# A change to a kernel

A Trainium2 kernel in Tile. Each change is traced through the code before it is run; then its result is given, and at the end why.

## The inputs

From the reference program:

~~~python
D_MODEL = 2048
BATCH = 1
SEQ = 256
DEPTH = 1
N_META = 16
Q_BLOCK = 128
HEAD_DIM = 128
FOX_HEADS = 6
FOX_W = FOX_HEADS * HEAD_DIM
DIFF_HEADS = 4
DIFF_QK = 64
DIFF_V = 128
DIFF_W = DIFF_HEADS * DIFF_V
CONV_CH = 768
CONV_WIDTH = 31
MIX_W = FOX_W + DIFF_W + CONV_CH
D_FF = 5632
FFN_CONV = 3
EPS = 1e-6
SUBLN_EPS = 1e-5
FOX_SCALE = HEAD_DIM ** -0.5
DIFF_SCALE = DIFF_QK ** -0.5
O_FQ = 0
O_FK = O_FQ + FOX_W
O_FV = O_FK + FOX_W
O_FF = O_FV + FOX_W
O_DQ = O_FF + FOX_HEADS
O_DK = O_DQ + DIFF_HEADS * 2 * DIFF_QK
O_DV = O_DK + DIFF_HEADS * 2 * DIFF_QK
O_CG = O_DV + DIFF_W
N_IN = O_CG + 2 * CONV_CH
kernel_name = "hymba_fox_conformer_diffattn_block"
_drawn_inputs = setup_inputs
def setup_inputs(seed: int = 0) -> dict:
    key = jax.random.key(seed)
    ks = jax.random.split(key, 24)
    f32 = jnp.float32
    def nrm(k, shape, scale):
        return jax.random.normal(k, shape, f32) * scale
    def gain(k, shape):
        return 1.0 + 0.05 * jax.random.normal(k, shape, f32)
    return {
        "x": nrm(ks[0], (BATCH, SEQ, D_MODEL), 1.0),
        "meta_tokens": nrm(ks[1], (N_META, D_MODEL), 1.0),
        "w_in": nrm(ks[2], (DEPTH, D_MODEL, N_IN), D_MODEL ** -0.5),
        "b_f": nrm(ks[3], (DEPTH, FOX_HEADS), 0.1),
        "lam_q1": nrm(ks[4], (DEPTH, DIFF_QK), 0.1),
        "lam_k1": nrm(ks[5], (DEPTH, DIFF_QK), 0.1),
        "lam_q2": nrm(ks[6], (DEPTH, DIFF_QK), 0.1),
        "lam_k2": nrm(ks[7], (DEPTH, DIFF_QK), 0.1),
        "g_sub": gain(ks[8], (DEPTH, DIFF_V)),
        "w_dw": nrm(ks[9], (DEPTH, CONV_WIDTH, CONV_CH), CONV_WIDTH ** -0.5),
        "b_dw": nrm(ks[10], (DEPTH, CONV_CH), 0.02),
        "ln_g": gain(ks[11], (DEPTH, CONV_CH)),
        "ln_b": nrm(ks[12], (DEPTH, CONV_CH), 0.02),
        "w_out": nrm(ks[13], (DEPTH, MIX_W, D_MODEL), MIX_W ** -0.5),
        "w_gate": nrm(ks[14], (DEPTH, D_MODEL, D_FF), D_MODEL ** -0.5),
        "w_up": nrm(ks[15], (DEPTH, D_MODEL, D_FF), D_MODEL ** -0.5),
        "w_ffn_conv": nrm(ks[16], (DEPTH, FFN_CONV, D_FF), FFN_CONV ** -0.5),
        "w_down": nrm(ks[17], (DEPTH, D_FF, D_MODEL), D_FF ** -0.5),
        "g_pre_mix": gain(ks[18], (DEPTH, D_MODEL)),
        "g_post_mix": gain(ks[19], (DEPTH, D_MODEL)),
        "g_pre_ffn": gain(ks[20], (DEPTH, D_MODEL)),
        "g_post_ffn": gain(ks[21], (DEPTH, D_MODEL)),
    }
def setup_inputs(seed=0):
    import zlib
    import numpy as np
    out = dict(_drawn_inputs(seed))
    spreads = {}
    factors = {'lam_k1': 3.619, 'lam_q2': 3.831, 'b_dw': 3.338, 'ln_b': 6.34}
    for name, (base, spread) in spreads.items():
        noise = np.random.default_rng([zlib.crc32(name.encode()), seed]).standard_normal(out[name].shape)
        drawn = base * np.exp(spread * noise) if base else spread * noise
        out[name] = __import__('jax').numpy.asarray(drawn.astype(out[name].dtype))
    for name, factor in factors.items():
        out[name] = (out[name] * factor).astype(out[name].dtype)
    return out
~~~

## The kernel

This version passes the check below. Parts that the changes do not touch are left out, as marked.

~~~python
from collections import deque
from contextlib import ExitStack
import concourse.bass as bass
import concourse.tile as tile
from concourse import mybir
from concourse.masks import make_identity
from concourse._compat import with_exitstack
F32 = mybir.dt.float32
F32R = mybir.dt.float32r
AF = mybir.ActivationFunctionType
ALU = mybir.AluOpType
AX = mybir.AxisListType
PSUM = bass.MemoryType.PSUM
DRAM = bass.MemoryType.DRAM
P = 128
D = 2048
NM = 16
SEQ = 256
T = NM + SEQ
Q0 = NM - 2
NQ = T - Q0
KT = D // P
FOXH, DIFFH = 6, 4
CW = 31
NC_ = 6
DFF = 5632
FT = DFF // P
EPS = 1e-6
SUBEPS = 1e-5
FOXS = 128 ** -0.5
DIFFS = 64 ** -0.5
LAM_INIT = 0.2
NEG = -1e30
O_FQ, O_FK, O_FV, O_FF = 0, 768, 1536, 2304
O_DQ = 2310
O_DK, O_DV, O_CG = O_DQ + 512, O_DQ + 1024, O_DQ + 1536
KORD = [10, 11, 12, 13, 14, 15, 6, 7, 8, 9, 0, 1, 2, 3, 4, 5]
V_G0, V_G1, V_G2, V_BDW, V_LNG, V_LNB, V_GSUB, V_FC, V_DW, V_BF = 0, 16, 32, 48, 54, 60, 66, 67, 199, 385
NV = 386
NSLOT = 128
def in_groups():
    t = lambda o, i: list(range(o + i * P, o + (i + 1) * P))
    a, g = (lambda i: ("a", i, t(O_CG, i))), (lambda i: ("g", i, t(O_CG + 768, i)))
    dq, dk, dv = (lambda i: ("dq", i, t(O_DQ, i))), (lambda i: ("dk", i, t(O_DK, i))), (lambda i: ("dv", i, t(O_DV, i)))
    q, k, v = (lambda i: ("q", i, t(O_FQ, i))), (lambda i: ("k", i, t(O_FK, i))), (lambda i: ("v", i, t(O_FV, i)))
    f = ("f", 0, list(range(O_FF, O_FF + 6)))
    return [
        [a(0), a(1), g(0), g(1)],
        [a(2), a(3), g(2), g(3)],
        [a(4), a(5), g(4), g(5)],
        [f, dq(0), dk(0), dv(0), dq(1)],
        [dk(1), dv(1), dq(2), dk(2)],
        [dv(2), dq(3), dk(3), dv(3)],
        [k(0), q(0), v(0), k(1)],
        [q(1), v(1), k(2), q(2)],
        [v(2), k(3), q(3), v(3)],
        [k(4), q(4), v(4), k(5)],
        [q(5), v(5)],
    ]
@with_exitstack
def hymba_kernel(ctx, tc, ins, out):
    nc = tc.nc
    const = ctx.enter_context(tc.tile_pool(name="const", bufs=1))
    big = ctx.enter_context(tc.tile_pool(name="big", bufs=NSLOT))
    wraw = ctx.enter_context(tc.tile_pool(name="wraw", bufs=3))
    whl = ctx.enter_context(tc.tile_pool(name="whl", bufs=4))
    psum = ctx.enter_context(tc.tile_pool(name="psum", bufs=8, space=PSUM))
    dpool = ctx.enter_context(tc.tile_pool(name="dram", bufs=1, space=DRAM))
    cnt = [0]
    def slot(n=T, dt=F32, p=P):
        cnt[0] += 1
        return big.tile([p, n], dt, tag="s", name=f"s{cnt[0]}")
    vec = const.tile([P, NV], F32, name="vec")
    nc.sync.dma_start(out=vec[:, 0:V_G1], in_=ins["vecs"][:, 0:V_G1])
    nc.gpsimd.dma_start(out=vec[:, V_G1:NV], in_=ins["vecs"][:, V_G1:NV])
    lamv = const.tile([P, 256], F32, name="lamv")
    nc.gpsimd.dma_start(out=lamv, in_=ins["lamv"].partition_broadcast(P))
    ident = const.tile([P, P], F32, name="ident")
    make_identity(nc, ident)
    ones = const.tile([P, P], F32, name="ones")
    nc.vector.memset(ones, 1.0)
    mhalf = const.tile([P, 4], F32, name="mhalf")
    nc.vector.memset(mhalf, -0.5)
    mask = const.tile([P, 416], F32, name="mask")
# ... lines 85 to 89 left out
    maskm = const.tile([2, NM], F32, name="maskm")
# ... lines 91 to 93 left out
    def col(base, i, n=P):
        return vec[0:n, base + i:base + i + 1]
    gs = const.tile([P, 1], F32, name="gs")
    nc.vector.tensor_scalar(out=gs, in0=vec[:, V_GSUB:V_GSUB + 1], scalar1=1.0 - LAM_INIT, scalar2=None, op0=ALU.mult)
    def rsqrt(out_t, in_t, n, d, eps, w):
        v = const.tile([P, 4], F32, name=f"var{cnt[0]}", tag="var", bufs=4)
        cnt[0] += 1
        nc.vector.tensor_scalar(out=v[0:n, 0:w], in0=in_t, scalar1=1.0 / d, scalar2=eps, op0=ALU.mult, op1=ALU.add)
        nc.gpsimd.tensor_tensor(out=out_t, in0=v[0:n, 0:w], in1=mhalf[0:n, 0:w], op=ALU.pow)
    def bcast(ps, r, segs):
        for (c, n, o) in segs:
            dg = const.tile([P, P], F32, name=f"dg{cnt[0]}", tag="dg", bufs=2)
            cnt[0] += 1
            nc.vector.tensor_scalar(out=dg[0:n, 0:n], in0=ident[0:n, 0:n], scalar1=r[0:n, c:c + 1], scalar2=None, op0=ALU.mult)
            nc.tensor.matmul(out=ps[:, o:o + n], lhsT=ones[0:n, :], rhs=dg[0:n, 0:n], start=True, stop=True)
    def token_rstd(s, d, eps, segs=((0, 2, 2), (2, P, 0), (2 + P, P, 1)), r=None):
        ps = bank()
        v = const.tile([P, 4], F32, name=f"rv{cnt[0]}", tag="rv", bufs=2)
        nc.vector.memset(v, 1.0)
        for o, n, c in segs:
            nc.tensor.matmul(out=ps[0:n, 2 * c:2 * c + 1], lhsT=s[:, o:o + n], rhs=ones[:, 0:1], start=True, stop=True)
            nc.vector.tensor_scalar(out=v[0:n, c:c + 1], in0=ps[0:n, 2 * c:2 * c + 1], scalar1=1.0 / d, scalar2=eps, op0=ALU.mult, op1=ALU.add)
        if r is None:
            r = const.tile([P, 4], F32, name=f"rt{cnt[0]}", tag="rt", bufs=2)
        nc.gpsimd.tensor_tensor(out=r, in0=v, in1=mhalf, op=ALU.pow)
        pb = bank()
        bcast(pb, r, [(c, n, o) for o, n, c in segs if not (o == Q0 and n == 2)])
        return pb
    def bank():
        cnt[0] += 1
        return psum.tile([P, 512], F32, tag="b", name=f"b{cnt[0]}")
    stream = []
    for gi, g in enumerate(in_groups()):
        ncol = sum(len(x[2]) for x in g)
# ... lines 128 to 142 left out
    def load(i):
        if i >= len(stream) or i in raws:
            return
        src, ncol, nk = stream[i]
        r = wraw.tile([P, nk * ncol], F32, tag="raw", name=f"raw{i}")
        nc.sync.dma_start(out=r, in_=src)
        raws[i] = r
    def split(i):
# ... lines 151 to 155 left out
        for h in range(2):
            hw = nk * ncol // 2
            hi = whl.tile([P, hw], F32R, tag="hi", name=f"hi{i}_{h}")
            lo = whl.tile([P, hw], F32R, tag="lo", name=f"lo{i}_{h}")
# ... lines 160 to 164 left out
    def chunk():
        i = pos[0]
        pos[0] += 1
        load(i)
        load(i + 1)
        load(i + 2)
        split(i)
        split(i + 1)
        res = splits.pop(i)
        return [(res[k // 2][0][:, k % 2, :], res[k // 2][1][:, k % 2, :]) for k in range(4)]
    bgs = [deque(), deque()]
    def pump(q, budget):
        while budget > 0 and bgs[q]:
            try:
                budget -= next(bgs[q][0]) or 0.0
            except StopIteration:
                bgs[q].popleft()
    def flush():
        pump(0, 1e9)
        pump(1, 1e9)
    def mm3(ps, wh, wl, xh, xl, first, last):
        nc.tensor.matmul(out=ps, lhsT=wh, rhs=xh, start=first, stop=False)
        nc.tensor.matmul(out=ps, lhsT=wh, rhs=xl, start=False, stop=False)
        nc.tensor.matmul(out=ps, lhsT=wl, rhs=xh, start=False, stop=last)
    wk = ctx.enter_context(tc.tile_pool(name="wk", bufs=2))
    xh, xl = [None] * KT, [None] * KT
    ssx = const.tile([P, T], F32, name="ssx")
    xs = [None] * KT
    def load_x(k):
        xs[k] = slot(T)
        nc.sync.dma_start(out=xs[k], in_=ins["xT"][k])
    def prep_x(k):
        xh[k], xl[k] = slot(T, F32R), slot(T, F32R)
        nc.scalar.mul(out=xh[k], in_=xs[k], mul=col(V_G0, k))
        nc.vector.scalar_tensor_tensor(out=xl[k], in0=xs[k], scalar=col(V_G0, k), in1=xh[k].bitcast(F32),
                                       op0=ALU.mult, op1=ALU.subtract)
    def square_x(k):
        if k == 0:
            nc.scalar.activation(out=ssx, in_=xs[k], func=AF.Square)
        else:
            nc.scalar.activation(out=xs[k], in_=xs[k], func=AF.Square)
            nc.vector.tensor_tensor(out=ssx, in0=ssx, in1=xs[k], op=ALU.add)
    raws[0] = wraw.tile([P, 4 * stream[0][1]], F32, tag="raw", name="raw0")
    res = []
    for h in range(2):
        res.append([whl.tile([P, 2 * 512], F32R, tag=t, name=f"{t}0_{h}").rearrange("p (k n) -> p k n", n=512) for t in ("hi", "lo")])
# ... lines 211 to 215 left out
        w, (hi, lo) = raws[0][:, k * 512:(k + 1) * 512], (t[:, k % 2, :] for t in res[k // 2])
        nc.scalar.copy(out=hi, in_=w)
        nc.vector.tensor_tensor(out=lo, in0=w, in1=hi.bitcast(F32), op=ALU.subtract)
    r0 = const.tile([P, 4], F32, name="r0")
    R0 = const.tile([P, T], F32, name="R0")
    r0f = const.tile([P, 4], F32, name="r0f")
    r0d = const.tile([P, 4], F32, name="r0d")
    def stats0():
        ps = token_rstd(ssx, float(D), EPS, ((Q0, 2, 3), (NM, P, 0), (NM + P, P, 1), (0, NM, 2)), r0)
        nc.scalar.copy(out=R0, in_=ps[:, 0:T])
        nc.vector.tensor_scalar(out=r0f, in0=r0, scalar1=FOXS, scalar2=None, op0=ALU.mult)
        nc.vector.tensor_scalar(out=r0d, in0=r0, scalar1=DIFFS, scalar2=None, op0=ALU.mult)
    nlam = const.tile([P, 1], F32, name="nlam")
    def lam():
        pr = const.tile([P, 2, 64], F32, name="lampr")
        l4 = lamv.rearrange("p (a b) -> p a b", b=64)
        nc.vector.tensor_tensor(out=pr, in0=l4[:, 0:2], in1=l4[:, 2:4], op=ALU.mult)
        sm = const.tile([P, 2], F32, name="lamsm")
        nc.vector.tensor_reduce(out=sm, in_=pr, op=ALU.add, axis=AX.X)
        ex = const.tile([P, 2], F32, name="lamex")
        nc.scalar.activation(out=ex, in_=sm, func=AF.Exp)
        df = const.tile([P, 1], F32, name="lamdf")
        nc.vector.tensor_tensor(out=df, in0=ex[:, 1:2], in1=ex[:, 0:1], op=ALU.subtract)
        nc.vector.tensor_scalar(out=nlam, in0=df, scalar1=LAM_INIT, scalar2=None, op0=ALU.subtract)
    yh, yl = [None] * KT, [None] * KT
    evs = {}
    ckb, cqA, cqM = [], const.tile([P, 2, 6], F32, name="cqA"), const.tile([2, 6], F32, name="cqM")
    def forget(ps):
        z = slot(T, p=6)
        nc.vector.tensor_tensor(out=z, in0=ps[0:6, 0:T], in1=R0[0:6], op=ALU.mult)
        bf = vec[0:6, V_BF:V_BF + 1]
        az = slot(T, p=6)
        nc.scalar.activation(out=az, in_=z, func=AF.Abs, bias=bf)
        nc.scalar.activation(out=az, in_=az, func=AF.Exp, scale=-1.0)
        nc.scalar.activation(out=az, in_=az, func=AF.Ln, bias=ones[0:6, 0:1])
        nc.vector.tensor_scalar(out=z, in0=z, scalar1=bf, scalar2=0.0, op0=ALU.add, op1=ALU.min)
        nc.vector.tensor_tensor(out=z, in0=z, in1=az, op=ALU.subtract)
        one6 = slot(T, p=6)
        nc.vector.memset(one6, 1.0)
        cT = slot(T, p=6)
        nc.vector.tensor_tensor_scan(out=cT, data0=one6, data1=z, initial=0.0, op0=ALU.mult, op1=ALU.add)
        cd = dpool.tile([FOXH, T], F32, name="cd")
        nc.gpsimd.dma_start(out=cd, in_=cT)
        for h in range(FOXH):
            t = slot()
            nc.gpsimd.dma_start(out=t, in_=cd[h:h + 1, :].partition_broadcast(P))
            ckb.append(t)
        p2 = bank()
        nc.tensor.transpose(out=p2[:, 0:6], in_=cT[:, NM:NM + P], identity=ident[0:6, 0:6])
        nc.tensor.transpose(out=p2[:, 6:12], in_=cT[:, NM + P:T], identity=ident[0:6, 0:6])
        nc.tensor.matmul(out=p2[0:2, 12:18], lhsT=cT[:, Q0:NM], rhs=ident[0:6, 0:6], start=True, stop=True)
        nc.vector.tensor_copy(out=cqA.rearrange("p a b -> p (a b)"), in_=p2[:, 0:12])
        nc.vector.tensor_copy(out=cqM, in_=p2[0:2, 12:18])
    u, acc = [None] * NC_, [None] * NC_
    def glu(i, pa_, pg):
        g = slot(T)
        nc.vector.tensor_tensor(out=g, in0=pg[:, 0:T], in1=R0, op=ALU.mult)
        nc.scalar.activation(out=g, in_=g, func=AF.Sigmoid)
        u[i] = slot(T)
        nc.vector.tensor_tensor(out=u[i], in0=pa_[:, 0:T], in1=R0, op=ALU.mult)
        nc.vector.tensor_tensor(out=u[i], in0=u[i], in1=g, op=ALU.mult)
    def conv(i):
        acc[i] = slot(NQ)
        for n, k in enumerate(range(CW - 1, -1, -1)):
            w = vec[:, V_DW + i * CW + k:V_DW + i * CW + k + 1]
            sh = Q0 - (CW - 1) + k
            j = max(0, -sh)
            src = u[i][:, j + sh:NQ + sh]
            if n == 0:
                nc.vector.tensor_scalar(out=acc[i], in0=src, scalar1=w, scalar2=col(V_BDW, i), op0=ALU.mult, op1=ALU.add)
            else:
                nc.vector.scalar_tensor_tensor(out=acc[i][:, j:NQ], in0=src, scalar=w, in1=acc[i][:, j:NQ], op0=ALU.mult, op1=ALU.add)
            if n % 2:
                yield 0.66
    def layernorm():
        s = slot(NQ)
        nc.vector.tensor_tensor(out=s, in0=acc[0], in1=acc[1], op=ALU.add)
        for i in range(2, NC_):
            nc.vector.tensor_tensor(out=s, in0=s, in1=acc[i], op=ALU.add)
            if i % 2:
                yield 0.8
        ps = bank()
        nc.tensor.matmul(out=ps[:, 0:NQ], lhsT=ones, rhs=s, start=True, stop=True)
        mu = slot(NQ)
        nc.scalar.mul(out=mu, in_=ps[:, 0:NQ], mul=1.0 / 768)
        yield 0.4
        for i in range(NC_):
            nc.vector.tensor_tensor(out=acc[i], in0=acc[i], in1=mu, op=ALU.subtract)
            q = slot(NQ)
            nc.scalar.activation(out=q, in_=acc[i], func=AF.Square)
            if i == 0:
                q0 = q
            elif i == 1:
                nc.vector.tensor_tensor(out=s, in0=q0, in1=q, op=ALU.add)
            else:
                nc.vector.tensor_tensor(out=s, in0=s, in1=q, op=ALU.add)
            yield 0.75
        rb = token_rstd(s, 768.0, EPS)
        R = slot(NQ)
        nc.scalar.copy(out=R, in_=rb[:, 0:NQ])
        yield 0.7
        for i in range(NC_):
            nc.vector.tensor_tensor(out=acc[i], in0=acc[i], in1=R, op=ALU.mult)
            nc.scalar.activation(out=acc[i], in_=acc[i], func=AF.Silu, scale=col(V_LNG, i), bias=col(V_LNB, i))
            put_y(10 + i, acc[i])
            yield 0.8
    def put_y(k, src, scale=None):
        yh[k], yl[k] = slot(NQ, F32R), slot(NQ, F32R)
        if scale is None:
            nc.scalar.copy(out=yh[k], in_=src)
            nc.vector.tensor_tensor(out=yl[k], in0=src, in1=yh[k].bitcast(F32), op=ALU.subtract)
        else:
            nc.scalar.mul(out=yh[k], in_=src, mul=scale)
            nc.vector.scalar_tensor_tensor(out=yl[k], in0=src, scalar=scale, in1=yh[k].bitcast(F32), op0=ALU.mult, op1=ALU.subtract)
    def values(vT, key):
        ps = bank()
        nc.tensor.transpose(out=ps[:, 0:P], in_=vT[:, 0:P], identity=ident)
        nc.tensor.transpose(out=ps[:, P:2 * P], in_=vT[:, NM:NM + P], identity=ident)
        nc.tensor.transpose(out=ps[:, 2 * P:3 * P], in_=vT[:, NM + P:T], identity=ident)
        v, vm = slot(2 * P), slot(P, p=NM)
        nc.scalar.mul(out=vm, in_=ps[0:NM, 0:P], mul=r0[0:NM, 2:3])
        nc.scalar.mul(out=v[:, 0:P], in_=ps[:, P:2 * P], mul=r0[:, 0:1])
        nc.scalar.mul(out=v[:, P:2 * P], in_=ps[:, 2 * P:3 * P], mul=r0[:, 1:2])
        return vm, v[:, 0:P], v[:, P:2 * P]
    def softmax_rows(qT, kT, biasA, biasB, biasM, rs, key):
        ps = bank()
        nc.tensor.matmul(out=ps[:, 0:144], lhsT=qT[:, 2:130], rhs=kT[:, 0:144], start=True, stop=True)
        nc.tensor.matmul(out=ps[:, 144:416], lhsT=qT[:, 130:258], rhs=kT[:, 0:T], start=True, stop=True)
        nc.tensor.matmul(out=ps[0:2, 416:432], lhsT=qT[:, 0:2], rhs=kT[:, 0:NM], start=True, stop=True)
        pA, pB = slot(160), slot(T)
        segs = ((pA[:, 0:144], ps[:, 0:144], biasA, P, 0), (pB, ps[:, 144:416], biasB, P, 1), (pA[0:2, 144:160], ps[0:2, 416:432], biasM, 2, 2))
        for p, s, b, n, c in segs:
            rc = 3 if c == 2 else c
            nc.vector.scalar_tensor_tensor(out=p, in0=s, scalar=rs[0:n, rc:rc + 1], in1=b, op0=ALU.mult, op1=ALU.add)
        yield 1.0
        nm = wk.tile([P, 3], F32, tag="nm", name=f"nm_{key}", bufs=3)
        sm = wk.tile([P, 3], F32, tag="sm", name=f"sm_{key}", bufs=3)
# ... lines 353 to 357 left out
        yield 0.9
        return [(pA[:, 0:144], P, 0), (pB, P, 1), (pA[0:2, 144:160], 2, 2)], sm
    def probsT(pr, key):
        pa, pb, pm = (x[0] for x in pr)
        tA, tB = bank(), bank()
        nc.tensor.transpose(out=tA[:, 0:P], in_=pa[:, 0:P], identity=ident)
        nc.tensor.transpose(out=tA[:, P:2 * P], in_=pb[:, 0:P], identity=ident)
        nc.tensor.transpose(out=tA[:, 2 * P:3 * P], in_=pa[:, 16:144], identity=ident)
        nc.tensor.transpose(out=tA[:, 3 * P:4 * P], in_=pb[:, 16:144], identity=ident)
        nc.tensor.transpose(out=tB[:, 0:P], in_=pb[:, 144:272], identity=ident)
        nc.tensor.matmul(out=tB[0:NM, P:P + 2], lhsT=pm, rhs=ident[0:2, 0:2], start=True, stop=True)
        ptm, pta, ptb = slot(NQ, p=NM), slot(2 * P), slot(P)
        nc.vector.tensor_copy(out=ptm[:, 0:2], in_=tB[0:NM, P:P + 2])
        nc.scalar.copy(out=ptm[:, 2:NQ], in_=tA[0:NM, 0:2 * P])
        nc.scalar.copy(out=pta, in_=tA[:, 2 * P:4 * P])
        nc.scalar.copy(out=ptb, in_=tB[:, 0:P])
        return ptm, pta, ptb
    def fox(h, qT, kT, vT):
        key = f"f{h}"
        vm, va, vb = values(vT, key)
        biA, biB = slot(144), slot(T)
        biasm = wk.tile([2, NM], F32, tag="biasm", name=f"biasm{h}")
        nc.vector.scalar_tensor_tensor(out=biA, in0=mask[:, 0:144], scalar=cqA[:, 0, h:h + 1], in1=ckb[h][:, 0:144], op0=ALU.add, op1=ALU.subtract)
        nc.vector.scalar_tensor_tensor(out=biB, in0=mask[:, 144:416], scalar=cqA[:, 1, h:h + 1], in1=ckb[h], op0=ALU.add, op1=ALU.subtract)
        nc.vector.scalar_tensor_tensor(out=biasm, in0=maskm, scalar=cqM[:, h:h + 1], in1=ckb[h][0:2, 0:NM], op0=ALU.add, op1=ALU.subtract)
        yield 0.9
        p, r = yield from softmax_rows(qT, kT, biA, biB, biasm, r0f, key)
        for x, n, c in p:
            nc.scalar.mul(out=x, in_=x, mul=r[0:n, c:c + 1])
        yield 0.4
        ptm, pta, ptb = probsT(p, key)
        yield 0.4
        o = bank()
        nc.tensor.matmul(out=o[:, 0:NQ], lhsT=vm, rhs=ptm, start=True, stop=False)
        nc.tensor.matmul(out=o[:, 2:NQ], lhsT=va, rhs=pta, start=False, stop=False)
        nc.tensor.matmul(out=o[:, 130:NQ], lhsT=vb, rhs=ptb, start=False, stop=True)
        put_y(h, o[:, 0:NQ])
        yield 0.4
    def diff(h, qT, kT, vT):
        key = f"d{h}"
        vm, va, vb = values(vT, key)
# ... lines 399 to 402 left out
        for (x, n, c), (y, _, _) in zip(p1, p2):
            nc.scalar.mul(out=x, in_=x, mul=ra[0:n, c:c + 1])
            nc.vector.scalar_tensor_tensor(out=x, in0=y, scalar=rb[0:n, c:c + 1], in1=x, op0=ALU.mult, op1=ALU.add)
        yield 1.0
        ptm, pta, ptb = probsT(p1, key)
        yield 0.4
        o = bank()
        nc.tensor.matmul(out=o[:, 0:P], lhsT=ptm[:, 2:130], rhs=vm, start=True, stop=False)
        nc.tensor.matmul(out=o[:, 0:P], lhsT=pta[:, 0:P], rhs=va, start=False, stop=True)
        nc.tensor.matmul(out=o[:, P:2 * P], lhsT=ptm[:, 130:258], rhs=vm, start=True, stop=False)
        nc.tensor.matmul(out=o[:, P:2 * P], lhsT=pta[:, P:2 * P], rhs=va, start=False, stop=False)
        nc.tensor.matmul(out=o[:, P:2 * P], lhsT=ptb, rhs=vb, start=False, stop=True)
        nc.tensor.matmul(out=o[0:2, 2 * P:3 * P], lhsT=ptm[:, 0:2], rhs=vm, start=True, stop=True)
        ss = wk.tile([P, 3], F32, tag="ss", name=f"ss{h}")
        nc.vector.memset(ss, 1.0)
        oo, om = slot(2 * P), slot(P, p=2)
        osegs = ((oo[:, 0:P], 0, P, 0), (oo[:, P:2 * P], P, P, 1), (om, 2 * P, 2, 2))
        for x, a, n, c in osegs:
            nc.scalar.activation(out=x, in_=o[0:n, a:a + P], func=AF.Square, accum_out=ss[0:n, c:c + 1])
        rr = wk.tile([P, 3], F32, tag="rr", name=f"rr{h}")
        rsqrt(rr, ss, P, 128.0, SUBEPS, 3)
        yield 0.3
        for x, a, n, c in osegs:
            nc.scalar.mul(out=x, in_=o[0:n, a:a + P], mul=rr[0:n, c:c + 1])
        ot = bank()
        nc.tensor.matmul(out=ot[:, 0:2], lhsT=om, rhs=ident[0:2, 0:2], start=True, stop=True)
        nc.tensor.transpose(out=ot[:, 2:130], in_=oo[:, 0:P], identity=ident)
        nc.tensor.transpose(out=ot[:, 130:258], in_=oo[:, P:2 * P], identity=ident)
# ... lines 431 to 433 left out
    def evac(kind, i, ps):
        if kind == "f":
            forget(ps)
            return
        if kind in ("a", "g"):
            st[kind, i] = ps
            if ("a", i) in st and ("g", i) in st:
                glu(i, st.pop(("a", i)), st.pop(("g", i)))
                bgs[0].append(conv(i))
                if i == NC_ - 1:
                    bgs[0].append(layernorm())
            return
        c = kind[-1]
        if c == "q":
            t = slot(NQ)
            nc.scalar.copy(out=t, in_=ps[:, 0:NQ])
        elif c == "k":
            t = slot(T)
            nc.vector.tensor_tensor(out=t, in0=ps[:, 0:T], in1=R0, op=ALU.mult)
        else:
            t = slot(T)
            nc.scalar.copy(out=t, in_=ps[:, 0:T])
        d = kind[0] == "d"
        st[d, c, i] = t
        if all((d, x, i) in st for x in "qkv"):
            q, k, v = (st.pop((d, x, i)) for x in "qkv")
            bgs[1].append(diff(i, q, k, v) if d else fox(i, q, k, v))
    CB, AB = 1.9, 1.7
    for gi, g in enumerate(in_groups()):
        offs, o = [], 0
        for kind, i, cols in g:
            offs.append(o)
            o += len(cols)
        pss = [bank() for _ in g]
        for c in range(4):
            if gi == 0 and c < 3:
                for k in range(4 * c + 4, 4 * c + 8):
                    load_x(k)
            ch = chunk()
            if gi == 0 and c < 3:
                for k in range(4 * c + 4, 4 * c + 8):
                    prep_x(k)
            for ti, (kind, i, cols) in enumerate(g):
                isq = kind in ("q", "dq")
                for kk in range(4):
# ... lines 479 to 492 left out
            pump(1, AB)
        for ti, (kind, i, cols) in enumerate(g):
            evac(kind, i, pss[ti])
    mg = [None] * KT
    sqa = const.tile([P, NQ], F32, name="sqa")
    for g in range(4):
        pss = [bank() for _ in range(4)]
        for c in range(4):
            if g == 0:
                pump(0, 4.0)
                pump(1, 3.0)
            ch = chunk()
            if any(yh[KORD[4 * c + kk]] is None for kk in range(4)):
                flush()
            for ti in range(4):
                for kk in range(4):
                    k = 4 * c + kk
                    wh, wl = (w[:, ti * P:(ti + 1) * P] for w in ch[kk])
                    mm3(pss[ti][:, 0:NQ], wh, wl, yh[KORD[k]], yl[KORD[k]], k == 0, k == KT - 1)
        for ti in range(4):
            j = 4 * g + ti
            mg[j] = slot(NQ)
            q = slot(NQ)
            if j == 0:
                nc.scalar.activation(out=sqa, in_=pss[ti][:, 0:NQ], func=AF.Square)
            else:
                nc.scalar.activation(out=q, in_=pss[ti][:, 0:NQ], func=AF.Square)
                nc.vector.tensor_tensor(out=sqa, in0=sqa, in1=q, op=ALU.add)
            nc.scalar.mul(out=mg[j], in_=pss[ti][:, 0:NQ], mul=col(V_G1, j))
    xr = []
    for j in range(KT):
        t = slot(NQ)
        nc.gpsimd.dma_start(out=t, in_=ins["xT"][j][:, Q0:T])
        xr.append(t)
    R1 = token_rstd(sqa, float(D), EPS)
    R1s = const.tile([P, NQ], F32, name="R1s")
    nc.scalar.copy(out=R1s, in_=R1[:, 0:NQ])
    hh, hl = [], []
    sq2 = const.tile([P, NQ], F32, name="sq2")
    for j in range(KT):
        nc.vector.tensor_tensor(out=mg[j], in0=mg[j], in1=R1s, op=ALU.mult)
        nc.vector.tensor_tensor(out=mg[j], in0=mg[j], in1=xr[j], op=ALU.add)
        a, b = slot(NQ, F32R), slot(NQ, F32R)
        nc.scalar.mul(out=a, in_=mg[j], mul=col(V_G2, j))
        nc.vector.scalar_tensor_tensor(out=b, in0=mg[j], scalar=col(V_G2, j), in1=a.bitcast(F32), op0=ALU.mult, op1=ALU.subtract)
        hh.append(a)
        hl.append(b)
    h1d = dpool.tile([SEQ, D], F32, name="h1d")
    R2s = const.tile([P, NQ], F32, name="R2s")
    def h1_rest():
        for j in range(KT):
            if j == 0:
                nc.scalar.activation(out=sq2, in_=mg[j], func=AF.Square)
            else:
                q = slot(NQ)
                nc.scalar.activation(out=q, in_=mg[j], func=AF.Square)
                nc.vector.tensor_tensor(out=sq2, in0=sq2, in1=q, op=ALU.add)
        R2 = token_rstd(sq2, float(D), EPS)
        nc.scalar.copy(out=R2s, in_=R2[:, 0:NQ])
        yield 1
        for t in range(2):
            for q4 in range(4):
                ps = bank()
                for jj in range(4):
                    nc.tensor.transpose(out=ps[:, jj * P:(jj + 1) * P], in_=mg[4 * q4 + jj][:, 2 + t * P:2 + (t + 1) * P], identity=ident)
                for i in range(2):
                    hs = slot(SEQ)
                    nc.scalar.copy(out=hs, in_=ps[:, i * SEQ:(i + 1) * SEQ])
                    nc.gpsimd.dma_start(out=h1d[t * P:(t + 1) * P, q4 * 512 + i * SEQ:q4 * 512 + (i + 1) * SEQ], in_=hs)
                yield 1
    bgs[0].append(h1_rest())
    ah, al = [], []
    for g in range(11):
        pg = [bank() for _ in range(4)]
        for c in range(4):
            ch = chunk()
            for ti in range(4):
                for kk in range(4):
                    k = 4 * c + kk
                    wh, wl = (w[:, ti * P:(ti + 1) * P] for w in ch[kk])
                    mm3(pg[ti][:, 0:NQ], wh, wl, hh[k], hl[k], k == 0, k == KT - 1)
            if g == 0 and c == 0:
                pump(0, 1)
        sg = []
        for ti in range(4):
            f = 4 * g + ti
            x = slot(NQ)
            nc.vector.tensor_tensor(out=x, in0=pg[ti][:, 0:NQ], in1=R2s, op=ALU.mult)
            y = slot(SEQ)
            w3 = [vec[:, V_FC + 3 * f + i:V_FC + 3 * f + i + 1] for i in range(3)]
            nc.scalar.mul(out=y, in_=x[:, 0:SEQ], mul=w3[0])
            nc.vector.scalar_tensor_tensor(out=y, in0=x[:, 1:1 + SEQ], scalar=w3[1], in1=y, op0=ALU.mult, op1=ALU.add)
            nc.vector.scalar_tensor_tensor(out=y, in0=x[:, 2:2 + SEQ], scalar=w3[2], in1=y, op0=ALU.mult, op1=ALU.add)
            nc.scalar.activation(out=y, in_=y, func=AF.Silu)
            sg.append(y)
        pu = [bank() for _ in range(4)]
        for c in range(4):
            ch = chunk()
            for ti in range(4):
                for kk in range(4):
                    k = 4 * c + kk
                    wh, wl = (w[:, ti * P:(ti + 1) * P] for w in ch[kk])
                    mm3(pu[ti][:, 0:SEQ], wh, wl, hh[k][:, 2:NQ], hl[k][:, 2:NQ], k == 0, k == KT - 1)
            if g >= 1:
                pump(0, 1)
        for ti in range(4):
            x = slot(SEQ)
            nc.vector.tensor_tensor(out=x, in0=pu[ti][:, 0:SEQ], in1=R2s[:, 2:NQ], op=ALU.mult)
            nc.vector.tensor_tensor(out=x, in0=x, in1=sg[ti], op=ALU.mult)
            a, b = slot(SEQ, F32R), slot(SEQ, F32R)
            nc.scalar.copy(out=a, in_=x)
            nc.vector.tensor_tensor(out=b, in0=x, in1=a.bitcast(F32), op=ALU.subtract)
            ah.append(a)
            al.append(b)
    flush()
    gp, fg = [], {}
    for i in range(8):
        t = slot(SEQ)
        nc.gpsimd.dma_start(out=t, in_=ins["gpost"][:, i * 256:(i + 1) * 256].partition_broadcast(P))
        gp.append(t)
    ht = {}
    for t in range(2):
        for i in range(8):
            x = slot(SEQ)
            nc.gpsimd.dma_start(out=x, in_=h1d[t * P:(t + 1) * P, i * 256:(i + 1) * 256])
            ht[t, i] = x
    ssf = const.tile([P, 2, 8], F32, name="ssf")
    for n in range(4):
        po = [bank() for _ in range(2)]
        for c in range(11):
            ch = chunk()
            for t in range(2):
                for kk in range(4):
                    k = 4 * c + kk
                    wh, wl = ch[kk]
                    s = slice(t * P, (t + 1) * P)
                    nc.tensor.matmul(out=po[t], lhsT=ah[k][:, s], rhs=wh, start=k == 0, stop=False)
                    nc.tensor.matmul(out=po[t], lhsT=ah[k][:, s], rhs=wl, start=False, stop=False)
                    nc.tensor.matmul(out=po[t], lhsT=al[k][:, s], rhs=wh, start=False, stop=k == FT - 1)
        for t in range(2):
            for i in range(2):
                x, j = slot(SEQ), slot(SEQ)
                nc.scalar.activation(out=j, in_=po[t][:, i * 256:(i + 1) * 256], func=AF.Square, accum_out=ssf[:, t, 2 * n + i:2 * n + i + 1])
                nc.vector.tensor_tensor(out=x, in0=po[t][:, i * 256:(i + 1) * 256], in1=gp[2 * n + i], op=ALU.mult)
                fg[t, 2 * n + i] = x
    for t in range(2):
        s = const.tile([P, 1], F32, name=f"fs{t}")
        nc.vector.tensor_reduce(out=s, in_=ssf[:, t, :], op=ALU.add, axis=AX.X)
        r = const.tile([P, 1], F32, name=f"fr{t}")
# ... lines 642 to 647 left out
def kernel(**inputs):
# ... lines 649 to 656 left out
    def tiled(w, kord, c):
        n = w.shape[1]
        w = w.reshape(-1, P, n)
        if kord is not None:
            w = w[kord]
        w = w.reshape(-1, c, P, n).transpose(0, 2, 1, 3)
        return w.reshape(-1, P, c * n)
# ... lines 664 to 690 left out
    for name, v in arr.items():
        feed[f"in_{name}"] = np.ascontiguousarray(v)
        ins[name] = nc.dram_tensor(f"in_{name}", v.shape, mybir.dt.from_np(v.dtype), kind="ExternalInput").ap()
    out = nc.dram_tensor("out_0", (SEQ, D), F32, kind="ExternalOutput").ap()
# ... lines 695 to 699 left out
~~~

## The check

Each version is built for the chip and then run in the instruction-level simulator with its race detector on. The run must end, and the outputs must be finite and agree with the reference within bounds. A version can fail by a data race, a semaphore race, a deadlock, NaN or inf, wrong values, a read of memory that it has not written, or a refusal by the build. The simulator fills memory that was never written with NaN and refuses most reads of bytes that still belong to an earlier tile. Tile gives a tile its slot at its first write; tiles of one tag take their slots in the order in which the code first writes them, while other ready work may be reordered; a deadlock over slots is found when the kernel is built.

## Change 1, to the kernel above

~~~diff
--- before.py
+++ after.py
@@ -37,7 +37,7 @@
 KORD = [10, 11, 12, 13, 14, 15, 6, 7, 8, 9, 0, 1, 2, 3, 4, 5]
 V_G0, V_G1, V_G2, V_BDW, V_LNG, V_LNB, V_GSUB, V_FC, V_DW, V_BF = 0, 16, 32, 48, 54, 60, 66, 67, 199, 385
 NV = 386
-NSLOT = 128
+SLOTS = dict(R=32, Y=32, C=12, K=6, Q=12, T=18, X=16)
 def in_groups():
     t = lambda o, i: list(range(o + i * P, o + (i + 1) * P))
     a, g = (lambda i: ("a", i, t(O_CG, i))), (lambda i: ("g", i, t(O_CG + 768, i)))
@@ -61,15 +61,15 @@
 def hymba_kernel(ctx, tc, ins, out):
     nc = tc.nc
     const = ctx.enter_context(tc.tile_pool(name="const", bufs=1))
-    big = ctx.enter_context(tc.tile_pool(name="big", bufs=NSLOT))
+    big = ctx.enter_context(tc.tile_pool(name="big", bufs=1))
     wraw = ctx.enter_context(tc.tile_pool(name="wraw", bufs=3))
     whl = ctx.enter_context(tc.tile_pool(name="whl", bufs=4))
-    psum = ctx.enter_context(tc.tile_pool(name="psum", bufs=8, space=PSUM))
+    psum = ctx.enter_context(tc.tile_pool(name="psum", bufs=1, space=PSUM))
     dpool = ctx.enter_context(tc.tile_pool(name="dram", bufs=1, space=DRAM))
     cnt = [0]
-    def slot(n=T, dt=F32, p=P):
+    def slot(tag, n=T, dt=F32, p=P):
         cnt[0] += 1
-        return big.tile([p, n], dt, tag="s", name=f"s{cnt[0]}")
+        return big.tile([p, n], dt, tag=tag, name=f"{tag}{cnt[0]}", bufs=SLOTS[tag])
     vec = const.tile([P, NV], F32, name="vec")
     nc.sync.dma_start(out=vec[:, 0:V_G1], in_=ins["vecs"][:, 0:V_G1])
     nc.gpsimd.dma_start(out=vec[:, V_G1:NV], in_=ins["vecs"][:, V_G1:NV])
@@ -119,9 +119,9 @@
         pb = bank()
         bcast(pb, r, [(c, n, o) for o, n, c in segs if not (o == Q0 and n == 2)])
         return pb
-    def bank():
+    def bank(tag="a"):
         cnt[0] += 1
-        return psum.tile([P, 512], F32, tag="b", name=f"b{cnt[0]}")
+        return psum.tile([P, 512], F32, tag=tag, name=f"{tag}{cnt[0]}", bufs=5 if tag == "m" else 3)
     stream = []
     for gi, g in enumerate(in_groups()):
         ncol = sum(len(x[2]) for x in g)
@@ -188,13 +188,13 @@
         nc.tensor.matmul(out=ps, lhsT=wl, rhs=xh, start=False, stop=last)
     wk = ctx.enter_context(tc.tile_pool(name="wk", bufs=2))
     xh, xl = [None] * KT, [None] * KT
-    ssx = const.tile([P, T], F32, name="ssx")
+    ssx = slot("C")
     xs = [None] * KT
     def load_x(k):
-        xs[k] = slot(T)
+        xs[k] = slot("X", T)
         nc.sync.dma_start(out=xs[k], in_=ins["xT"][k])
     def prep_x(k):
-        xh[k], xl[k] = slot(T, F32R), slot(T, F32R)
+        xh[k], xl[k] = slot("R", T, F32R), slot("R", T, F32R)
         nc.scalar.mul(out=xh[k], in_=xs[k], mul=col(V_G0, k))
         nc.vector.scalar_tensor_tensor(out=xl[k], in0=xs[k], scalar=col(V_G0, k), in1=xh[k].bitcast(F32),
                                        op0=ALU.mult, op1=ALU.subtract)
@@ -241,23 +241,23 @@
     evs = {}
     ckb, cqA, cqM = [], const.tile([P, 2, 6], F32, name="cqA"), const.tile([2, 6], F32, name="cqM")
     def forget(ps):
-        z = slot(T, p=6)
+        z = slot("T", T, p=6)
         nc.vector.tensor_tensor(out=z, in0=ps[0:6, 0:T], in1=R0[0:6], op=ALU.mult)
         bf = vec[0:6, V_BF:V_BF + 1]
-        az = slot(T, p=6)
+        az = slot("T", T, p=6)
         nc.scalar.activation(out=az, in_=z, func=AF.Abs, bias=bf)
         nc.scalar.activation(out=az, in_=az, func=AF.Exp, scale=-1.0)
         nc.scalar.activation(out=az, in_=az, func=AF.Ln, bias=ones[0:6, 0:1])
         nc.vector.tensor_scalar(out=z, in0=z, scalar1=bf, scalar2=0.0, op0=ALU.add, op1=ALU.min)
         nc.vector.tensor_tensor(out=z, in0=z, in1=az, op=ALU.subtract)
-        one6 = slot(T, p=6)
+        one6 = slot("T", T, p=6)
         nc.vector.memset(one6, 1.0)
-        cT = slot(T, p=6)
+        cT = slot("T", T, p=6)
         nc.vector.tensor_tensor_scan(out=cT, data0=one6, data1=z, initial=0.0, op0=ALU.mult, op1=ALU.add)
         cd = dpool.tile([FOXH, T], F32, name="cd")
         nc.gpsimd.dma_start(out=cd, in_=cT)
         for h in range(FOXH):
-            t = slot()
+            t = slot("K")
             nc.gpsimd.dma_start(out=t, in_=cd[h:h + 1, :].partition_broadcast(P))
             ckb.append(t)
         p2 = bank()
@@ -268,14 +268,14 @@
         nc.vector.tensor_copy(out=cqM, in_=p2[0:2, 12:18])
     u, acc = [None] * NC_, [None] * NC_
     def glu(i, pa_, pg):
-        g = slot(T)
+        g = slot("C", T)
         nc.vector.tensor_tensor(out=g, in0=pg[:, 0:T], in1=R0, op=ALU.mult)
         nc.scalar.activation(out=g, in_=g, func=AF.Sigmoid)
-        u[i] = slot(T)
+        u[i] = slot("C", T)
         nc.vector.tensor_tensor(out=u[i], in0=pa_[:, 0:T], in1=R0, op=ALU.mult)
         nc.vector.tensor_tensor(out=u[i], in0=u[i], in1=g, op=ALU.mult)
     def conv(i):
-        acc[i] = slot(NQ)
+        acc[i] = slot("C", NQ)
         for n, k in enumerate(range(CW - 1, -1, -1)):
             w = vec[:, V_DW + i * CW + k:V_DW + i * CW + k + 1]
             sh = Q0 - (CW - 1) + k
@@ -288,7 +288,7 @@
             if n % 2:
                 yield 0.66
     def layernorm():
-        s = slot(NQ)
+        s = slot("C", NQ)
         nc.vector.tensor_tensor(out=s, in0=acc[0], in1=acc[1], op=ALU.add)
         for i in range(2, NC_):
             nc.vector.tensor_tensor(out=s, in0=s, in1=acc[i], op=ALU.add)
@@ -296,12 +296,12 @@
                 yield 0.8
         ps = bank()
         nc.tensor.matmul(out=ps[:, 0:NQ], lhsT=ones, rhs=s, start=True, stop=True)
-        mu = slot(NQ)
+        mu = slot("C", NQ)
         nc.scalar.mul(out=mu, in_=ps[:, 0:NQ], mul=1.0 / 768)
         yield 0.4
         for i in range(NC_):
             nc.vector.tensor_tensor(out=acc[i], in0=acc[i], in1=mu, op=ALU.subtract)
-            q = slot(NQ)
+            q = slot("C", NQ)
             nc.scalar.activation(out=q, in_=acc[i], func=AF.Square)
             if i == 0:
                 q0 = q
@@ -311,7 +311,7 @@
                 nc.vector.tensor_tensor(out=s, in0=s, in1=q, op=ALU.add)
             yield 0.75
         rb = token_rstd(s, 768.0, EPS)
-        R = slot(NQ)
+        R = slot("C", NQ)
         nc.scalar.copy(out=R, in_=rb[:, 0:NQ])
         yield 0.7
         for i in range(NC_):
@@ -320,7 +320,7 @@
             put_y(10 + i, acc[i])
             yield 0.8
     def put_y(k, src, scale=None):
-        yh[k], yl[k] = slot(NQ, F32R), slot(NQ, F32R)
+        yh[k], yl[k] = slot("Y", NQ, F32R), slot("Y", NQ, F32R)
         if scale is None:
             nc.scalar.copy(out=yh[k], in_=src)
             nc.vector.tensor_tensor(out=yl[k], in0=src, in1=yh[k].bitcast(F32), op=ALU.subtract)
@@ -332,7 +332,7 @@
         nc.tensor.transpose(out=ps[:, 0:P], in_=vT[:, 0:P], identity=ident)
         nc.tensor.transpose(out=ps[:, P:2 * P], in_=vT[:, NM:NM + P], identity=ident)
         nc.tensor.transpose(out=ps[:, 2 * P:3 * P], in_=vT[:, NM + P:T], identity=ident)
-        v, vm = slot(2 * P), slot(P, p=NM)
+        v, vm = slot("T", 2 * P), slot("T", P, p=NM)
         nc.scalar.mul(out=vm, in_=ps[0:NM, 0:P], mul=r0[0:NM, 2:3])
         nc.scalar.mul(out=v[:, 0:P], in_=ps[:, P:2 * P], mul=r0[:, 0:1])
         nc.scalar.mul(out=v[:, P:2 * P], in_=ps[:, 2 * P:3 * P], mul=r0[:, 1:2])
@@ -342,7 +342,7 @@
         nc.tensor.matmul(out=ps[:, 0:144], lhsT=qT[:, 2:130], rhs=kT[:, 0:144], start=True, stop=True)
         nc.tensor.matmul(out=ps[:, 144:416], lhsT=qT[:, 130:258], rhs=kT[:, 0:T], start=True, stop=True)
         nc.tensor.matmul(out=ps[0:2, 416:432], lhsT=qT[:, 0:2], rhs=kT[:, 0:NM], start=True, stop=True)
-        pA, pB = slot(160), slot(T)
+        pA, pB = slot("T", 160), slot("T", T)
         segs = ((pA[:, 0:144], ps[:, 0:144], biasA, P, 0), (pB, ps[:, 144:416], biasB, P, 1), (pA[0:2, 144:160], ps[0:2, 416:432], biasM, 2, 2))
         for p, s, b, n, c in segs:
             rc = 3 if c == 2 else c
@@ -366,7 +366,7 @@
         nc.tensor.transpose(out=tA[:, 3 * P:4 * P], in_=pb[:, 16:144], identity=ident)
         nc.tensor.transpose(out=tB[:, 0:P], in_=pb[:, 144:272], identity=ident)
         nc.tensor.matmul(out=tB[0:NM, P:P + 2], lhsT=pm, rhs=ident[0:2, 0:2], start=True, stop=True)
-        ptm, pta, ptb = slot(NQ, p=NM), slot(2 * P), slot(P)
+        ptm, pta, ptb = slot("T", NQ, p=NM), slot("T", 2 * P), slot("T", P)
         nc.vector.tensor_copy(out=ptm[:, 0:2], in_=tB[0:NM, P:P + 2])
         nc.scalar.copy(out=ptm[:, 2:NQ], in_=tA[0:NM, 0:2 * P])
         nc.scalar.copy(out=pta, in_=tA[:, 2 * P:4 * P])
@@ -375,7 +375,7 @@
     def fox(h, qT, kT, vT):
         key = f"f{h}"
         vm, va, vb = values(vT, key)
-        biA, biB = slot(144), slot(T)
+        biA, biB = slot("T", 144), slot("T", T)
         biasm = wk.tile([2, NM], F32, tag="biasm", name=f"biasm{h}")
         nc.vector.scalar_tensor_tensor(out=biA, in0=mask[:, 0:144], scalar=cqA[:, 0, h:h + 1], in1=ckb[h][:, 0:144], op0=ALU.add, op1=ALU.subtract)
         nc.vector.scalar_tensor_tensor(out=biB, in0=mask[:, 144:416], scalar=cqA[:, 1, h:h + 1], in1=ckb[h], op0=ALU.add, op1=ALU.subtract)
@@ -415,7 +415,7 @@
         nc.tensor.matmul(out=o[0:2, 2 * P:3 * P], lhsT=ptm[:, 0:2], rhs=vm, start=True, stop=True)
         ss = wk.tile([P, 3], F32, tag="ss", name=f"ss{h}")
         nc.vector.memset(ss, 1.0)
-        oo, om = slot(2 * P), slot(P, p=2)
+        oo, om = slot("T", 2 * P), slot("T", P, p=2)
         osegs = ((oo[:, 0:P], 0, P, 0), (oo[:, P:2 * P], P, P, 1), (om, 2 * P, 2, 2))
         for x, a, n, c in osegs:
             nc.scalar.activation(out=x, in_=o[0:n, a:a + P], func=AF.Square, accum_out=ss[0:n, c:c + 1])
@@ -445,13 +445,13 @@
             return
         c = kind[-1]
         if c == "q":
-            t = slot(NQ)
+            t = slot("Q", NQ)
             nc.scalar.copy(out=t, in_=ps[:, 0:NQ])
         elif c == "k":
-            t = slot(T)
+            t = slot("Q")
             nc.vector.tensor_tensor(out=t, in0=ps[:, 0:T], in1=R0, op=ALU.mult)
         else:
-            t = slot(T)
+            t = slot("Q")
             nc.scalar.copy(out=t, in_=ps[:, 0:T])
         d = kind[0] == "d"
         st[d, c, i] = t
@@ -464,7 +464,7 @@
         for kind, i, cols in g:
             offs.append(o)
             o += len(cols)
-        pss = [bank() for _ in g]
+        pss = [bank("m") for _ in g]
         for c in range(4):
             if gi == 0 and c < 3:
                 for k in range(4 * c + 4, 4 * c + 8):
@@ -494,9 +494,9 @@
         for ti, (kind, i, cols) in enumerate(g):
             evac(kind, i, pss[ti])
     mg = [None] * KT
-    sqa = const.tile([P, NQ], F32, name="sqa")
+    sqa = slot("Q", NQ)
     for g in range(4):
-        pss = [bank() for _ in range(4)]
+        pss = [bank("m") for _ in range(4)]
         for c in range(4):
             if g == 0:
                 pump(0, 4.0)
@@ -511,8 +511,8 @@
                     mm3(pss[ti][:, 0:NQ], wh, wl, yh[KORD[k]], yl[KORD[k]], k == 0, k == KT - 1)
         for ti in range(4):
             j = 4 * g + ti
-            mg[j] = slot(NQ)
-            q = slot(NQ)
+            mg[j] = slot("X", NQ)
+            q = slot("T", NQ)
             if j == 0:
                 nc.scalar.activation(out=sqa, in_=pss[ti][:, 0:NQ], func=AF.Square)
             else:
@@ -521,18 +521,18 @@
             nc.scalar.mul(out=mg[j], in_=pss[ti][:, 0:NQ], mul=col(V_G1, j))
     xr = []
     for j in range(KT):
-        t = slot(NQ)
+        t = slot("C" if j < 12 else "K", NQ)
         nc.gpsimd.dma_start(out=t, in_=ins["xT"][j][:, Q0:T])
         xr.append(t)
     R1 = token_rstd(sqa, float(D), EPS)
-    R1s = const.tile([P, NQ], F32, name="R1s")
+    R1s = slot("Q", NQ)
     nc.scalar.copy(out=R1s, in_=R1[:, 0:NQ])
     hh, hl = [], []
-    sq2 = const.tile([P, NQ], F32, name="sq2")
+    sq2 = slot("Q", NQ)
     for j in range(KT):
         nc.vector.tensor_tensor(out=mg[j], in0=mg[j], in1=R1s, op=ALU.mult)
         nc.vector.tensor_tensor(out=mg[j], in0=mg[j], in1=xr[j], op=ALU.add)
-        a, b = slot(NQ, F32R), slot(NQ, F32R)
+        a, b = slot("R", NQ, F32R), slot("R", NQ, F32R)
         nc.scalar.mul(out=a, in_=mg[j], mul=col(V_G2, j))
         nc.vector.scalar_tensor_tensor(out=b, in0=mg[j], scalar=col(V_G2, j), in1=a.bitcast(F32), op0=ALU.mult, op1=ALU.subtract)
         hh.append(a)
@@ -544,7 +544,7 @@
             if j == 0:
                 nc.scalar.activation(out=sq2, in_=mg[j], func=AF.Square)
             else:
-                q = slot(NQ)
+                q = slot("T", NQ)
                 nc.scalar.activation(out=q, in_=mg[j], func=AF.Square)
                 nc.vector.tensor_tensor(out=sq2, in0=sq2, in1=q, op=ALU.add)
         R2 = token_rstd(sq2, float(D), EPS)
@@ -556,14 +556,16 @@
                 for jj in range(4):
                     nc.tensor.transpose(out=ps[:, jj * P:(jj + 1) * P], in_=mg[4 * q4 + jj][:, 2 + t * P:2 + (t + 1) * P], identity=ident)
                 for i in range(2):
-                    hs = slot(SEQ)
+                    hs = slot("T", SEQ)
                     nc.scalar.copy(out=hs, in_=ps[:, i * SEQ:(i + 1) * SEQ])
                     nc.gpsimd.dma_start(out=h1d[t * P:(t + 1) * P, q4 * 512 + i * SEQ:q4 * 512 + (i + 1) * SEQ], in_=hs)
                 yield 1
     bgs[0].append(h1_rest())
     ah, al = [], []
+    tmp = lambda g: "T" if g < 5 else "X"
+    ATAGS = ["Y"] * 16 + ["C"] * 6 + ["K"] * 3 + ["Q"] * 6 + ["T"] * 9 + ["X"] * 4
     for g in range(11):
-        pg = [bank() for _ in range(4)]
+        pg = [bank("m") for _ in range(4)]
         for c in range(4):
             ch = chunk()
             for ti in range(4):
@@ -576,16 +578,16 @@
         sg = []
         for ti in range(4):
             f = 4 * g + ti
-            x = slot(NQ)
+            x = slot(tmp(g), NQ)
             nc.vector.tensor_tensor(out=x, in0=pg[ti][:, 0:NQ], in1=R2s, op=ALU.mult)
-            y = slot(SEQ)
+            y = slot(tmp(g), SEQ)
             w3 = [vec[:, V_FC + 3 * f + i:V_FC + 3 * f + i + 1] for i in range(3)]
             nc.scalar.mul(out=y, in_=x[:, 0:SEQ], mul=w3[0])
             nc.vector.scalar_tensor_tensor(out=y, in0=x[:, 1:1 + SEQ], scalar=w3[1], in1=y, op0=ALU.mult, op1=ALU.add)
             nc.vector.scalar_tensor_tensor(out=y, in0=x[:, 2:2 + SEQ], scalar=w3[2], in1=y, op0=ALU.mult, op1=ALU.add)
             nc.scalar.activation(out=y, in_=y, func=AF.Silu)
             sg.append(y)
-        pu = [bank() for _ in range(4)]
+        pu = [bank("a"), bank("a"), bank("a"), bank("m")]
         for c in range(4):
             ch = chunk()
             for ti in range(4):
@@ -596,10 +598,11 @@
             if g >= 1:
                 pump(0, 1)
         for ti in range(4):
-            x = slot(SEQ)
+            x = slot(tmp(g), SEQ)
             nc.vector.tensor_tensor(out=x, in0=pu[ti][:, 0:SEQ], in1=R2s[:, 2:NQ], op=ALU.mult)
             nc.vector.tensor_tensor(out=x, in0=x, in1=sg[ti], op=ALU.mult)
-            a, b = slot(SEQ, F32R), slot(SEQ, F32R)
+            at_ = ATAGS[4 * g + ti]
+            a, b = slot(at_, SEQ, F32R), slot(at_, SEQ, F32R)
             nc.scalar.copy(out=a, in_=x)
             nc.vector.tensor_tensor(out=b, in0=x, in1=a.bitcast(F32), op=ALU.subtract)
             ah.append(a)
@@ -607,18 +610,18 @@
     flush()
     gp, fg = [], {}
     for i in range(8):
-        t = slot(SEQ)
+        t = slot("X", SEQ)
         nc.gpsimd.dma_start(out=t, in_=ins["gpost"][:, i * 256:(i + 1) * 256].partition_broadcast(P))
         gp.append(t)
     ht = {}
     for t in range(2):
         for i in range(8):
-            x = slot(SEQ)
+            x = slot("R", SEQ)
             nc.gpsimd.dma_start(out=x, in_=h1d[t * P:(t + 1) * P, i * 256:(i + 1) * 256])
             ht[t, i] = x
     ssf = const.tile([P, 2, 8], F32, name="ssf")
     for n in range(4):
-        po = [bank() for _ in range(2)]
+        po = [bank("m"), bank("a")]
         for c in range(11):
             ch = chunk()
             for t in range(2):
@@ -631,7 +634,7 @@
                     nc.tensor.matmul(out=po[t], lhsT=al[k][:, s], rhs=wh, start=False, stop=k == FT - 1)
         for t in range(2):
             for i in range(2):
-                x, j = slot(SEQ), slot(SEQ)
+                x, j = slot("R", SEQ), const.tile([P, SEQ], F32, name=f"jk{n}_{t}_{i}", tag="jk", bufs=2)
                 nc.scalar.activation(out=j, in_=po[t][:, i * 256:(i + 1) * 256], func=AF.Square, accum_out=ssf[:, t, 2 * n + i:2 * n + i + 1])
                 nc.vector.tensor_tensor(out=x, in0=po[t][:, i * 256:(i + 1) * 256], in1=gp[2 * n + i], op=ALU.mult)
                 fg[t, 2 * n + i] = x
~~~

### Trace

1. The hunks, in order.
 - `SLOTS` replaces `NSLOT`: R=32, Y=32, C=12, K=6, Q=12, T=18, X=16.
 - `big` and `psum` get `bufs=1` with a count per tile; `slot` takes a tag; `bank` has tag "m" (5) or "a" (3, the default).
 - `ssx` moves to C, `xs` to X, `xh/xl` to R.
 - `forget` uses T for its four tiles and K for `ckb`.
 - `glu`, `conv` and `layernorm` use C; `put_y` uses Y; attention temporaries use T; the q/k/v evacuations use Q.
 - Input groups and the mix product use "m" banks; `sqa`, `R1s`, `sq2` go to Q; `mg` to X; `xr` to C and K; `hh/hl` to R.
 - `h1_rest`: `q` and `hs` go to T, its PSUM tiles stay on the default "a".
 - FFN: temporaries T for g<5, then X; `pg` four "m"; `pu` three "a" and one "m"; `ah/al` by `ATAGS`.
 - Down product: `gp` on X, `ht` and `fg` on R, `po` one "m" and one "a"; `j` becomes a "jk" tile with 2 buffers.

2. Space and arguments. 32+32+12+6+12+18+16 = 128, the former slot count. Four const tiles of about 1 KiB leave and two of 1 KiB arrive, so SBUF does not grow. PSUM is 5+3 = 8 banks. Every printed `slot` call now names a tag. Lines inside `diff`, `softmax_rows`, `split` and the final loop are left out; the diff changes none of them.

3. R, Y and X. R: 16 `xh`+`xl` pairs fill 32, and `hh/hl` reuse them after the input groups end. Then 16 `ht` and 16 `fg` tiles make 32. Y: 16 `yh/yl` pairs, then 16 `ATAGS` pairs, 32 each time. X: 16 `xs`, then 16 `mg`, whose last readers are the transposes in `h1_rest`. Those are all emitted by the end of g=2, and X temporaries begin at g=5. At the end four `ah/al` pairs and 8 `gp` make 16. These counts hold.

4. C: can u and acc overfill 12? The g tiles die at once. At most six u and six acc would be live, and conv(i) ends u[i]. In `layernorm` six acc, `s`, `mu`, `q0` and `q` make 10. `ssx` ends with `stats0`. For `xr`, twelve C and four K slots are free after `flush()`. Later `ATAGS` takes six pairs of C and three of K, exactly 12 and 6. It fits.

5. Q: four diff heads give 12 tiles by group 5. Each later pump spends `AB` = 1.7 four times a group, so by group 6's evacuation 12 × 1.7 = 20.4 of budget has passed. The printed diff yields plus two softmax passes (1.9 each if lines 399 to 402 call it twice) come to about 6 a head. Roughly three heads are then done, 9 slots free for `k(0), q(0), v(0), k(1)`. Fox heads cost 4.0 and keep up. `sqa`, `R1s` and `sq2` are over long before the six `ATAGS` Q pairs at k=25 to 30.

6. T in attention: only the head at the front of `bgs[1]` runs. The printed diff tiles are 2 for values, 4 for the two softmax passes, 3 for `probsT` and 2 for `oo, om`, or 11 of 18. Fox has 9. `ATAGS` T pairs (18 tiles) start at k=31, g=7, after T temporaries stop at g=5. The count holds.

7. "a" banks in the attention part. `diff` keeps `o` across `yield 0.3`. In that gap `layernorm` may take `token_rstd`'s `ps` and `pb`: three in all. `o` is read before `ot` is written. Three suffice there. "m": group 3 uses five, and each `evac` frees its bank without needing a later group.

8. FFN, g=0. `pump(0, 1)` after c=0 of `pg` runs `h1_rest` to its first `yield 1`: the squares, `R2`, `R2s`. Two "a" banks are used and read. Then `pu = [bank("a"), bank("a"), bank("a"), bank("m")]` holds all three "a" banks until its evacuation. With `pg`'s four, "m" is at five. No pump follows in g=0, because `if g >= 1:` guards it.

9. FFN, g=1. The `pg` loop finishes and eight T tiles (`x`, `y` for four ti) are written. In `pu`, c=0 writes pu[0], pu[1], pu[2] for the first time, so all three "a" banks are taken. Their readers are `in0=pu[ti][:, 0:SEQ]` after the c loop. Then `if g >= 1: pump(0, 1)` resumes `h1_rest` at t=0, q4=0: `ps = bank()`, a fourth "a" tile while three are live. Does this block for ever?

10. Bank alone: the transposes need only `mg` and `ident`, and the `pu` matmuls of c=1 to 3 do not depend on them. Other ready work may be reordered, so the matmuls could go ahead, pu[0] be evacuated, and its bank pass to `ps`. The shortage alone is therefore not a cycle.

11. The evacuation of pu[0] is `x = slot(tmp(g), SEQ)` followed by `nc.vector.tensor_tensor(out=x, in0=pu[ti][:, 0:SEQ], ...)`. At g=1 `tmp(g)` is "T". The pump has already emitted `hs = slot("T", SEQ)` with `nc.scalar.copy(out=hs, in_=ps[:, ...])`. Tiles of one tag are first written in code order, so that `x` cannot take its slot before `hs` has.

12. Following the chain: `hs` waits for the transposes into `ps`. `ps` waits for an "a" bank, held by pu[0], pu[1] or pu[2]. Each is released only after its read into its `x`. Each such `x` is a T tile behind `hs`. The chain closes on itself. Free T slots do not help, since the order binds, not the count. The fourth product, pu[3] on "m", releases no "a" bank, and its `x` is behind `hs` too.

13. Could an earlier pump drain `h1_rest` first? `pump` stops once budget 1 is spent, and the first `yield 1` spends it at g=0. The next call is the one in g=1's `pu` loop; `flush()` comes only after g=10. Nothing drains it. In the version before, `ps` came from 8 shared banks: `pg`'s four are freed by evacuations already emitted, so `pu`'s four and `ps` fit.

14. Down product, briefly: `po` takes one of five "m" and one of three "a", and "jk" has two tiles whose data nobody printed reads. Nothing there is met earlier.

15. Weighing: the SBUF counts close. The PSUM split leaves `h1_rest` needing a fourth "a" bank inside `pu`'s lifetime, and the T order ties the release of those banks to `hs`. The cycle lies in fixed emission order and is independent of timing. The forecast is a deadlock over slots, found at the build, at g=1 of the FFN loop.

Verdict before the run: it deadlocks (chance of passing: 7 in 100).

### Result

The version deadlocked.

~~~text
DeadlockException: Deadlock detected!
Tile a532_6103 (needed by I-6104, InstMatmult from kernel.py::557) is waiting for a slot of tag 'a' of pool 'psum' (bufs=3); all of that tag's slots are held by a528_6041, a529_6042, a530_6043.
Tile m571_6616 (needed by I-6663, InstMatmult from kernel.py::186) is waiting for a slot of tag 'm' of pool 'psum' (bufs=5); all of that tag's slots are held by m531_6044, m556_6349, m557_6350, m558_6351, m559_6352.
Tile hi82_0_6688 (needed by I-6690, InstTensorCopy from kernel.py::161) is waiting for a slot of tag 'hi' of pool 'whl' (bufs=4); all of that tag's slots are held by hi80_0_6529, hi80_1_6533, hi81_0_6619, hi81_1_6623.
Tile raw85_6824 (needed by I-6825, InstDMACopy from kernel.py::148) is waiting for a slot of tag 'raw' of pool 'wraw' (bufs=3); all of that tag's slots are held by raw82_6617, raw83_6686, raw84_6755.
If the tiles on a line above must be live at the same time, raise bufs= for their tag or give some of them another tag.
  line 698, in kernel: with tile.TileContext(nc) as tc:
~~~

## Trying a fix

Steps 9, 11 and 12 found this fault. a532 is the `ps` of `h1_rest`, and a528, a529 and a530 are `pu[0:3]` at g=1. m531 is `pu[3]`; m571, hi82 and raw85 queue behind the cycle. This repair leaves one "a" bank free while `pu` is live.

~~~diff
--- before.py
+++ after.py
@@ -588,5 +588,5 @@
             nc.scalar.activation(out=y, in_=y, func=AF.Silu)
             sg.append(y)
-        pu = [bank("a"), bank("a"), bank("a"), bank("m")]
+        pu = [bank("a"), bank("a"), bank("m"), bank("m")]
         for c in range(4):
             ch = chunk()
~~~

With `pu` on two "a" and two "m" banks, each `ps` takes the third "a" bank and its copies free it before the next pump. The new load is on "m": `pg` needs four and `pu` two of five, but their lifetimes do not overlap in code order, because each evacuation is emitted first. PSUM stays at eight banks. T holds four `y` plus short-lived `hs`. A later fault, such as in the final loop, remains a small risk. Chance of passing: 90 in 100.

The patched version passed the check.

The run confirms that one "a" bank left free for `ps` removes the deadlock, and that no second fault hid behind it in the check; it was not run on a chip. The patch cures the fault. It gives up an overlap: `pg` and `pu` now ask for six "m" banks of five, so the sixth can be written only once one of the other five has been evacuated. Moving the g >= 1 pumps behind the `pu` evacuations would be another place to mend, untested. None of a trip's pumps could stay in the `pu` loop, and at least two a trip would have to run behind the evacuations, because the X temporaries from g=5 on reuse the slots of `mg`, which the transposes in `h1_rest` must have read by then.

## Why change 1 failed

The rule that decides the case is stated under "The check": tiles of one tag are first written in the order in which the code writes them. It puts the evacuation's `x` behind `hs`, although the `pu` matmuls themselves may run ahead. The message lists the bank holders but not this order. Before the change all 8 banks shared one tag, so four `pu` tiles and one `ps` fitted, and the same order did no harm.

On a chip. The build stops while the instructions are being ordered, so no program exists and nothing reaches a chip.

The trace in hindsight. The forecast was right. Steps 9 to 12 decided it, and they hold: the fourth "a" tile, the shortage that alone would clear, and the T order that closes the cycle. The waiting and held tiles of the next trip fit step 10: matmuls did run ahead. Steps 5 and 6 rested partly on left-out lines, namely both softmax passes of `diff` and the lines before `pump(1, AB)`. The patched version passed with the same `SLOTS`, which settles their doubts about Q and T for this check.

To carry over. When a shared pool is split into tags with fixed counts, count the live tiles wherever other work that takes from the same pool is emitted, as at a generator pump inside a loop. Then check whether the evacuation that frees a bank writes a tag whose earlier tile, in code order, waits for that bank.
